# A change to a kernel

A Trainium2 kernel in raw Bass. Each change is traced through the code before it is run; then its result is given, and at the end why.

## The inputs

From the reference program:

~~~python
D_MODEL = 1024
BATCH = 1
SEQ = 2048
DEPTH = 1
DEC_BATCH = 1
DEC_SEQ = 32
PAST_LEN = 2048
CHUNK = 64
CONV_DIM = D_MODEL // 2
CONV_W = 3
N_HEADS = 8
HEAD_DIM = 64
ATT_DIM = N_HEADS * HEAD_DIM
QBLOCK = 128
FORGET_BIAS = 2.0
LN_EPS = 1e-5
ALPHA = (2.0 * DEPTH) ** 0.25
BETA = (8.0 * DEPTH) ** -0.25
IN_COLS = 4 * CONV_DIM + 3 * ATT_DIM + N_HEADS + ATT_DIM + 2 * D_MODEL
kernel_name = "hybrid_shortconv_fox_stream_step"
_drawn_inputs = setup_inputs
def setup_inputs(seed: int = 0) -> dict:
    key = jax.random.key(seed)
    ks = jax.random.split(key, 18)
    n = jax.random.normal
    f32 = jnp.float32
    return {
        "x_prompt": n(ks[0], (BATCH, SEQ, D_MODEL), f32),
        "x_sample": n(ks[1], (DEC_BATCH, DEC_SEQ, D_MODEL), f32),
        "cache_k": n(ks[2], (DEPTH, DEC_BATCH, PAST_LEN, N_HEADS, HEAD_DIM), f32),
        "cache_v": n(ks[3], (DEPTH, DEC_BATCH, PAST_LEN, N_HEADS, HEAD_DIM), f32),
        "cache_logf": jax.nn.log_sigmoid(FORGET_BIAS + n(ks[4], (DEPTH, DEC_BATCH, PAST_LEN, N_HEADS), f32)),
        "state_conv": n(ks[5], (DEPTH, DEC_BATCH, CONV_W - 1, CONV_DIM), f32),
        "ln_in_g": 1.0 + 0.02 * n(ks[6], (D_MODEL,), f32),
        "ln_in_b": 0.02 * n(ks[7], (D_MODEL,), f32),
        "w_in": n(ks[8], (DEPTH, D_MODEL, IN_COLS), f32) * D_MODEL ** -0.5,
        "b_f": FORGET_BIAS + 0.1 * n(ks[9], (DEPTH, N_HEADS), f32),
        "conv_w": n(ks[10], (DEPTH, CONV_W, CONV_DIM), f32) * CONV_W ** -0.5,
        "w_proj_a": n(ks[11], (DEPTH, CONV_DIM, D_MODEL), f32) * (CONV_DIM ** -0.5 * BETA),
        "w_proj_b": n(ks[12], (DEPTH, ATT_DIM, D_MODEL), f32) * (ATT_DIM ** -0.5 * BETA),
        "w_out": n(ks[13], (DEPTH, D_MODEL, D_MODEL), f32) * (D_MODEL ** -0.5 * BETA),
        "ln_g": 1.0 + 0.02 * n(ks[14], (DEPTH, D_MODEL), f32),
        "ln_b": 0.02 * n(ks[15], (DEPTH, D_MODEL), f32),
    }
def setup_inputs(seed=0):
    import zlib
    import numpy as np
    out = dict(_drawn_inputs(seed))
    spreads = {}
    factors = {'cache_k': 6.839,
     'cache_v': 5.028,
     'cache_logf': 8.0,
     'state_conv': 4.178,
     'ln_g': 2.875,
     'ln_b': 2.865}
    for name, (base, spread) in spreads.items():
        noise = np.random.default_rng([zlib.crc32(name.encode()), seed]).standard_normal(out[name].shape)
        drawn = base * np.exp(spread * noise) if base else spread * noise
        out[name] = __import__('jax').numpy.asarray(drawn.astype(out[name].dtype))
    for name, factor in factors.items():
        out[name] = (out[name] * factor).astype(out[name].dtype)
    return out
~~~

## The kernel

This version passes the check below. Parts that the changes do not touch are left out, as marked.

~~~python
from contextlib import ExitStack
import concourse.bass as bass
from concourse import mybir
F32 = mybir.dt.float32
F32R = mybir.dt.float32r
BF16 = mybir.dt.bfloat16
ALU = mybir.AluOpType
ACT = mybir.ActivationFunctionType
AX_X = mybir.AxisListType.X
P = 128
D = 1024
KT = D // P
SEQ = 2048
DEC = 32
PAST = 2048
T = SEQ + DEC
# ... lines 17 to 22 left out
ATT = H * HD
# ... lines 24 to 31 left out
MASKED = -1e30
CKW = SEQ + PAST + DEC
GT = 696
CK = GT // 2
NG = 3
HK = KT // 2
# ... lines 38 to 44 left out
NBLK = 6
# ... lines 46 to 50 left out
def build(nc, x_prompt, x_sample, cache_k, cache_v, cache_logf, state_conv, ln_in, w_tiles, w_f, b_f,
# ... lines 52 to 54 left out
    held = []
    def clear():
        nc.clear_and_free_semaphores(held)
# ... lines 58 to 61 left out
    s = dict(
# ... lines 63 to 65 left out
        zb=dram("silu_zb", (ATT, T)), g=dram("merge_gates", (2 * D, T)),
        yah=dram("ya_hi", (CONV, T)), yal=dram("ya_lo", (CONV, T)),
        ybh=dram("yb_hi", (ATT, T)), ybl=dram("yb_lo", (ATT, T)),
        ck=dram("forget_rows", (2, H, CKW)), sums=dram("sums", (H, SEQ)), rcps=dram("rcps", (H, SEQ)), mixed=dram("mixed", (D, T)),
        w_mixed=dram("w_mixed", (PER * len(MIXED), P, 2 * HK * P)),
    )
    g_out = [nc.alloc_semaphore(name=f"g_out{i}") for i in range(2)]
    lead = lead_tensors(nc)
# ... lines 74 to 80 stand in the diff
    def sb(name, shape, dt=F32):
        return ctx.enter_context(nc.sbuf_tensor(f"{tag}_{name}", shape, dt))
    def pb(name, shape=(P, 512), dt=F32):
        return ctx.enter_context(nc.psum_tensor(f"{tag}_{name}", list(shape), dt))
    def sem(name):
        held.append(nc.alloc_semaphore(name=f"{tag}_{name}"))
        return held[-1]
# ... lines 88 to 92 left out
    def __call__(self, name, shape, at, dt=F32):
# ... lines 94 to 96 left out
def lead_tensors(nc):
    sb, me = Place(nc, "at"), Stage()
    me.main = sb("main", [P, 2, 4, SEQ], 0, F32R)
    me.km = [sb(f"km{i}", [HD + 4, SEQ], (20480, 43072)[i], F32R) for i in range(2)]
    me.qm = [sb(f"qm{i}", [HD + 4, SEQ], (22528, 45120)[i], F32R) for i in range(2)]
    me.max_in1 = nc.alloc_semaphore(name="at_max_in1")
    me.eye = sb("eye", [P, P], 49216)
    me.eye_b = sb("eye_b", [P, P], 49472, BF16)
    me.mask_b = sb("mask_b", [P, P], 49536, BF16)
    me.piece_max = sb("piece_max", [P, NB, NQ], 49600)
    me.row_max = sb("row_max", [P, NB], 49664)
    me.neg_max = sb("neg_max", [P, 2 * NB], 49680, F32R)
    me.neg_rows = sb("neg_rows", [2 * NB, P], 49712)
# ... lines 110 to 116 left out
def norm_rows(n):
    return P if n % NBLK < NBLK - 1 else GT - (NBLK - 1) * P
# ... lines 119 to 128 left out
    at = LEAD_PER * (i - LEAD_AT)
    return range(at + first, at + last) if 0 <= at < NU else ()
def turn_uses():
    at, u = {}, 0
    for n in range(NBLK):
        for half in range(2):
# ... lines 135 to 137 left out
        for what, before in (("k", 2), ("v", 1)):
# ... lines 139 to 155 left out
def front(nc, held, s, g_out, lead, x_prompt, x_sample, ln_in, w_tiles, w_f, b_f, conv_w, cache_logf, state_conv, ident, causal,
          k_prompt, v_prompt, logf_prompt, conv_prompt, k_sample, v_sample, logf_sample, conv_sample):
    with ExitStack() as ctx:
        _, pb, sem = tools(nc, ctx, held, "fr")
        sb = Place(nc, "fr")
        scr = sb("scr", [P, 3 * D], 0)
        gain = sb("gain", [P, D], 3072)
        shift = sb("shift", [P, D], 4096)
# ... lines 164 to 166 left out
        s2 = sb("s2", [P, HK, P], 17936)
        U = sb("u", [P, GT + 2 * (CW - 1)], 18448)
        conv = sb("conv", [P, GT + CW - 1], 19152)
        u2 = sb("u2", [P, CK], 19856)
        ht = sb("ht", [P, KT, GT], 20480)
        xl = sb("xl", [P, NPRO, HK, CK], 26048, F32R)
        wq = sb("wq", [P, 2, NPRO, HK, P], 35792, F32R)
        oh = sb("oh", [P, 2, NBLK * P], 42960, F32R)
# ... lines 175 to 180 stand in the diff
        res = sb("res", [P, 2, 2, GT], 49872)
        u3 = sb("u3", [P, CK], 52656)
# ... lines 183 to 187 left out
        (km0, km1), (qm0, qm1), eye, eye_b, mask_b = lead.km, lead.qm, lead.eye, lead.eye_b, lead.mask_b
# ... lines 189 to 194 left out
        power, bias, last_c = small[:, 34:35], small[0:H, 35:36], small[0:H, 36:37]
        edge = small[:, 40:48].rearrange("p (j x) -> p j x", j=CONV // P)
        cw = small[:, 48:60].rearrange("p (j x) -> p j x", j=CONV // P)
        bank_a, bank_b, bank_c, bank_d = pb("a"), pb("b"), pb("c"), pb("d")
        tb = [pb(f"t{i}") for i in range(2)]
        fb = [pb(f"f{i}") for i in range(2)]
        wh, wl = wq[:, 0], wq[:, 1]
        x_slots = [scr[:, i * D:(i + 1) * D] for i in range(3)]
        first_slots = x_slots + [raw[1][:, i].rearrange("p k n -> p (k n)") for i in range(2)]
        first_slots.append(res[:, :, :, :].rearrange("p a b t -> p (a b t)")[:, 0:D])
# ... lines 205 to 210 stand in the diff
        stats_done, aggr_done, var_done, rstd_done, coef_done, xn_done, gained, h_done = (
            sem(x) for x in ("stats", "aggr", "var", "rstd", "coef", "xn", "gained", "h_done"))
        turned, t_read = sem("turned"), sem("t_read")
# ... lines 214 to 236 left out
        uses = turn_uses()
# ... lines 238 to 254 left out
        def x_row(n):
            return first_slots[n] if n < NBLK else x_slots[n % 3]
# ... lines 257 to 281 left out
        def _(sp):
            def load_x(n):
                at = GT * (n // NBLK) + P * (n % NBLK)
                rows, q = norm_rows(n), x_in[n % NBLK]
                if n >= NBLK:
                    before = n - NBLK if n < NBLK + 3 else n - 3
                    sp.wait_ge(h_out[before % NBLK], 16 * (before // NBLK) + 16)
                    sp.wait_ge(t_read, uses["norm", before, 1] + 1)
                if n < NG * NBLK - 1:
                    sp.dma_start(x_row(n)[0:rows], x_prompt[at:at + rows, :]).then_inc(q, 16)
                    return
                m = SEQ - at
                sp.dma_start(x_row(n)[0:m], x_prompt[at:SEQ, :]).then_inc(q, 16)
                sp.dma_start(x_row(n)[m:m + DEC], x_sample).then_inc(q, 16)
                sp.dma_start(x_row(n)[m + DEC:rows], x_sample[0:rows - m - DEC, :]).then_inc(q, 16)
# ... lines 297 to 303 stand in the diff
                    sp.wait_ge(*lo_ready(i - 2, 5))
                    sp.wait_ge(w_lo[2], i - 1)
                    if i - 2 < PER:
                        sp.wait_ge(*lo_ready(i - 2, 6))
                for x, t in enumerate(weight_tiles(i)):
                    half = slice(0 if x == 0 or i < PER else HK, KT)
                    sp.dma_start(raw[i % 2][:, x, half], w_tiles[t][:, half]).then_inc(raw_in[i % 2], 16)
# ... lines 311 to 314 left out
            def bring_w(i, idx):
# ... lines 316 to 318 left out
                sp.dma_start(wq[:, :, idx].bitcast(F32), s["w_mixed"][len(MIXED) * (i % PER) + MIXED.index(idx)]
                             .rearrange("p (a k n) -> p a k n", a=2, k=HK)).then_inc(w_back[idx], 16)
# ... lines 321 to 332 left out
            def rows_out(i, what, to, to_sample):
# ... lines 334 to 338 left out
                rest = min(GT, SEQ - at) - full
# ... lines 340 to 342 left out
            def v_split_out(i, n):
                g, ch = i // PER, channels(i)
                at, full = g * GT, (NBLK - 1) * P
                rest = min(GT, T - at) - full
# ... lines 347 to 353 left out
            def load_lead():
# ... lines 355 to 363 left out
                sp.dma_start(mask[:, :], causal).then_inc(lead_in, 16)
# ... lines 365 to 380 left out
            def load_lead_next():
                sp.wait_ge(lead_ones, 7)
                rows = slice(HD, 2 * HD)
                for to, of in ((km1[0:HD, :], s["kh"][rows, 0:SEQ]), (qm1[0:HD, :], s["qh"][rows, 0:SEQ]),
# ... lines 385 to 397 stand in the diff
            sp.dma_start(past_rows[:, :, :], cache_logf.rearrange("(b p) h -> p b h", p=P)).then_inc(past_in, 16)
            for n in range(NBLK):
                store_h(n)
                if n == 4:
                    for m in (3, 4):
                        sp.wait_ge(h_out[m], 16)
                    sp.wait_ge(turned, uses["norm", 4, 1] + 1)
                    load_w(1)
            for i in range(NSETS + 2):
# ... lines 407 to 461 left out
                if i % PER == 4 and i < NSETS:
# ... lines 463 to 468 left out
                    rest = n - full
# ... lines 470 to 511 left out
        def _(pe):
            def product(i, idx):
# ... lines 514 to 531 left out
                for k in range(HK):
                    first = idx in (0, 1, 4, 5) and k == 0
                    skip = not idx in (0, 1, 4, 5)
                    end = k == HK - 1
# ... lines 536 to 539 left out
            def turn_bank(u):
                if u >= 2:
                    pe.wait_ge(t_read, u - 1)
# ... lines 543 to 551 stand in the diff
                                            eye[0:rows, 0:rows])
                    last.then_inc(turned, 1)
            def turn_rows(what, i, x):
                for half in range(2):
                    to = turn_bank(uses[what, i, half])
                    for b in range(4 * half, min(4 * half + 4, NBLK)):
                        w = min(P, GT - b * P)
                        last = pe.transpose(to[0:w, (b % 4) * P:(b % 4 + 1) * P], res[:, i % 2, x, b * P:b * P + w],
                                            eye[:, :])
                    last.then_inc(turned, 1)
# ... lines 562 to 576 left out
            def lead_unit(u):
# ... lines 578 to 586 left out
                last = pe.matmul(bank[:, 0:w], qm0[0:HD + 2, i * P:(i + 1) * P], km0[0:HD + 2, c * QW:c * QW + w],
                                 start=True, stop=(c < i // 4))
# ... lines 589 to 595 stand in the diff
                live = i < NSETS
                if live:
# ... lines 598 to 654 left out
        def _(act):
            def high_w(i, idx):
                if i:
                    act.wait_ge(prod, done(i - 1, idx))
                if i and idx in MIXED:
                    act.wait_ge(w_kept[idx], 16 * i)
                if idx == 0:
                    act.wait_ge(raw_in[i % 2], 32 * (i // 2) + 32)
                if idx in (1, 3, 4, 6):
                    act.wait_ge(w_sum, 4 * i + {3: 1, 4: 2, 1: 3, 6: 4}[idx])
                act.activation(wh[:, idx], operand(i, idx), ACT.Copy).then_inc(w_hi[idx], 1)
            def high_x(g, k):
                if g:
                    act.wait_ge(prod, done(PER * g - 1, k))
                if k in (0, 2):
                    act.wait_ge(t_read, uses["norm", NBLK * g + (2 if g == 0 else NBLK - 1), 1] + 1)
                if k == 6:
                    act.wait_ge(t_read, uses["norm", NBLK * g + NBLK - 1, 1] + 1)
                if k in (1, 3, 4, 5):
                    act.wait_ge(x_sum, 4 * g + {3: 1, 4: 2, 1: 3, 5: 4}[k])
                act.activation(xh[:, k], x_source(k), ACT.Copy).then_inc(x_hi, 1)
            def evict_norm(n):
                rows, at = norm_rows(n), (n % NBLK) * P
                if n >= NBLK and n % NBLK == 0:
                    act.wait_ge(x_lo, NPRO * (n // NBLK))
                for half in range(2):
                    u = uses["norm", n, half]
                    act.wait_ge(turned, u + 1)
# ... lines 683 to 688 stand in the diff
                    act.wait_ge(ol_done, 4 * (i // 6) + 2)
                for half in range(2):
                    u = uses[what, i, half]
                    n = 4 if half == 0 else NBLK - 4
                    act.wait_ge(turned, u + 1)
                    to = rb[:, 4 * half:4 * half + n, :]
                    src = tb[u % 2][:, 0:n * P].rearrange("p (a c) -> p a c", a=n)
                    if half == 0:
                        act.activation(to, src, ACT.Copy).then_inc(t_read, 1)
                    else:
                        act.activation(to[:, 0:1], src[:, 0:1], ACT.Copy)
                        w = GT - (NBLK - 1) * P
                        act.activation(to[0:w, 1:2], src[0:w, 1:2], ACT.Copy).then_inc(t_read, 1)
            def normalise(n):
                r, b = slice(0, norm_rows(n)), n % 2
                act.wait_ge(coef_done, n + 1)
                act.activation(x_row(n)[r], x_row(n)[r], ACT.Identity, bias=nmr[r, b:b + 1],
                               scale=rstd[r, b:b + 1]).then_inc(xn_done, 1)
            def high_out(n, src):
                act.wait_ge(oh_out[n % 2], oh_before(n))
                act.activation(oh[:, n % 2, 0:GT], src, ACT.Copy).then_inc(oh_done, 1)
            def res_free(i):
                was = kind_of(i - 2)
                r = (i - 2) // 6
                if was == "G":
                    act.wait_ge(g_out[i % 2], 32 * r + 32)
# ... lines 715 to 717 left out
                if was == "KV":
                    act.wait_ge(ol_done, 4 * r + 1)
                    act.wait_ge(turned, uses["k", i - 2, 1] + 1)
# ... lines 721 to 724 left out
            def copy_p1(i):
                act.wait_ge(prod, done(i, 0))
# ... lines 727 to 741 stand in the diff
            high_x(0, 4)
            high_x(0, 1)
            high_w(0, 4)
            high_w(0, 1)
            high_w(0, 3)
            high_w(0, 5)
# ... lines 748 to 750 left out
            act.activation(wf[:, :, 0:H], wf32[:, :, :], ACT.Copy).then_inc(wf_hi, 1)
            for i in range(NSETS + 2):
# ... lines 753 to 805 left out
                if live and i % PER == 1:
                    act.wait_ge(x_lo, NPRO * g + (4 if g else 5))
                    act.wait_ge(x_sum, 4 * g + 4)
                    for c in range(2):
                        act.wait_ge(f_done, 2 * g + c + 1)
                        act.activation(fcum[:, c * CK:(c + 1) * CK], fb[c][32:32 + H, 0:CK], ACT.Copy).then_inc(zl_done, 1)
# ... lines 812 to 817 left out
                if live and i % PER == 4:
                    n = GT if g < NG - 1 else LAST_PROMPT
                    act.wait_ge(summed, g + 1)
                    act.activation(fz[:, 0:n].bitcast(F32R), fcum[:, 0:n], ACT.Copy, scale=-8.0).then_inc(fhi_done, 1)
                    u = uses["logf", g]
                    if g:
                        act.wait_ge(lr_out, 32 * g)
                    w = GT - (NBLK - 1) * P
                    full = (NBLK - 1) * H
                    act.wait_ge(turned, u + 1)
                    act.activation(lr[:, 0:NBLK - 1, :].rearrange("p a h -> p (a h)"), tb[u % 2][:, 0:full], ACT.Copy)
# ... lines 829 to 835 stand in the diff
                        act.wait_ge(turned, u + 1)
                        act.activation(past_c[:, q * 512:(q + 1) * 512], tb[u % 2][0:H, :], ACT.Copy).then_inc(t_read, 1)
                if i == 2 * PER + 10:
                    for half in range(2):
# ... lines 840 to 844 left out
                        act.activation(past_h[half][:, :].bitcast(F32R), past_c[:, at], ACT.Copy, scale=-8.0).then_inc(past_hi, 1)
                if i == 2 * PER + 12:
                    act.wait_ge(summed, NG + 1)
                    tail = slice(LAST_PROMPT, LAST_VALID)
                    act.activation(fz[:, tail].bitcast(F32R), fcum[:, tail], ACT.Copy, scale=-8.0).then_inc(fhi_done, 1)
# ... lines 850 to 862 left out
                if live and i % PER == 2:
# ... lines 864 to 866 left out
                    act.activation(fe, fe, ACT.Exp, scale=-1.0).then_inc(soft, 1)
                    act.wait_ge(soft, 3 * g + 2)
                    act.activation(fe, fe, ACT.Ln, bias=1.0).then_inc(soft, 1)
        @block.vector
        def _(dve):
            def stat(n):
                r, b = slice(0, norm_rows(n)), n % 2
                x = x_row(n)[r]
                dve.wait_ge(x_in[n % NBLK], x_in_total(n))
                dve.bn_stats(stats[r, b, 0:6], x[:, 0:512])
                dve.bn_stats(stats[r, b, 6:12], x[:, 512:1024]).then_inc(stats_done, 1)
                dve.wait_ge(stats_done, n + 1)
                dve.bn_aggr(mv[r, b, :], stats[r, b, :]).then_inc(aggr_done, 1)
                dve.wait_ge(aggr_done, n + 1)
                dve.tensor_scalar(var[r, b:b + 1], mv[r, b, 1:2], EPS, None, ALU.add).then_inc(var_done, 1)
            def coef(n):
                r, b = slice(0, norm_rows(n)), n % 2
                dve.wait_ge(rstd_done, n + 1)
                dve.tensor_scalar(nmr[r, b:b + 1], mv[r, b, 0:1], rstd[r, b:b + 1], -1.0, ALU.mult, ALU.mult)\
                   .then_inc(coef_done, 1)
# ... lines 887 to 896 stand in the diff
                dve.tensor_tensor(operand(i, 3), operand(i, 0), operand(i, 4), ALU.subtract).then_inc(w_sum, 1)
                dve.tensor_tensor(operand(i, 4), operand(i, 4), operand(i, 5), ALU.add).then_inc(w_sum, 1)
# ... lines 899 to 944 left out
            def frames(i):
# ... lines 946 to 966 left out
                dve.tensor_scalar(conv[:, 0:L], U[:, 0:L], cw[:, j, 0:1], None, ALU.mult).then_inc(conv_done, 1)
            def taps(i):
                j, r, g = KINDS[i % PER][1], i // 6, i // PER
                L = GT if g < NG - 1 else GT + CW - 1
                for x in range(1, CW):
                    dve.wait_ge(conv_done, 3 * r + x)
                    dve.scalar_tensor_tensor(out=conv[:, 0:L], in0=U[:, x:x + L], scalar=cw[:, j, x:x + 1],
                                             in1=conv[:, 0:L], op0=ALU.mult, op1=ALU.add).then_inc(conv_done, 1)
            def gated(i):
# ... lines 976 to 979 left out
                if g < NG - 1:
                    dve.tensor_tensor(y, y, conv[:, 0:GT], ALU.mult).then_inc(y1_done, 1)
                else:
                    n = LAST_PROMPT
                    dve.tensor_tensor(y[:, 0:n], y[:, 0:n], conv[:, 0:n], ALU.mult)
                    dve.tensor_tensor(y[:, n:GT], y[:, n:GT], conv[:, n + 2:GT + 2], ALU.mult).then_inc(y1_done, 1)
                dve.wait_ge(y1_done, r + 1)
                dve.tensor_tensor(y, y, res[:, b, 0, :], ALU.mult).then_inc(y2_done, 1)
            dve.memset(U[:, 0:CW - 1], 0.0).then_inc(edge_done, 1)
            dve.memset(ones[:, :], 1.0).then_inc(edge_done, 1)
            dve.memset(wf[:, 0:HK, :].bitcast(F32), 0.0).then_inc(zeroed, 1)
# ... lines 991 to 1003 stand in the diff
                dve.tensor_tensor(upper[:, :, AH], upper[:, :, AH], tmp[1], ALU.subtract).then_inc(x_sum, 1)
            def second_sum(i):
# ... lines 1006 to 1009 left out
                dve.tensor_tensor(u2[:, :], bank_b[:, 0:CK], p1[:, :], ALU.add).then_inc(u2_done, 1)
# ... lines 1011 to 1017 left out
            dve.wait_ge(t_read, uses["norm", NBLK - 1, 1] + 1)
# ... lines 1019 to 1031 left out
            for i in range(NSETS + 2):
# ... lines 1033 to 1166 left out
                if i == 2 * PER + 11:
                    dve.wait_ge(past_sum, 4)
                    tail = slice(LAST_PROMPT, LAST_VALID)
                    dve.tensor_tensor_scan(fcum[:, tail], ones[:, 0:1].broadcast_to([H, DEC]), flf[:, tail], past_c[:, PAST - 1:PAST],
                                           ALU.mult, ALU.add).then_inc(summed, 1)
                if i == 2 * PER + 13:
                    dve.wait_ge(summed, NG + 1)
                    for half in range(2):
                        dve.wait_ge(past_hi, half + 1)
                        at = slice(half * PAST // 2, (half + 1) * PAST // 2)
                        dve.scalar_tensor_tensor(out=past_c[:, at].bitcast(F32R), in0=past_c[:, at], scalar=-8.0,
                                                 in1=past_h[half][:, :], op0=ALU.mult, op1=ALU.subtract)
                    dve.wait_ge(fhi_done, NG + 1)
                    tail = slice(LAST_PROMPT, LAST_VALID)
                    dve.scalar_tensor_tensor(out=fe[:, tail].bitcast(F32R), in0=fcum[:, tail], scalar=-8.0, in1=fz[:, tail],
                                             op0=ALU.mult, op1=ALU.subtract).then_inc(past_lo, 2)
        @block.gpsimd
        def _(pool):
# ... lines 1185 to 1205 stand in the diff
                pool.memset(t[HD:HD + 4, :].bitcast(F32), 1.0).then_inc(lead_ones, 1)
            pool.wait_ge(lead_ones, 2)
# ... lines 1208 to 1220 left out
def project(pe, out, parts):
    for i, (w_hi, w_lo, x_hi, x_lo) in enumerate(parts):
        pe.matmul(out, w_hi, x_hi, start=(i == 0), stop=False)
# ... lines 1224 to 1235 stand in the diff
            att.sync(sp, sam)
            tail_loads(sp, s, att, sam, mrg, out)
        @block.tensor
        def _(pe):
            att.tensor(pe)
            sam.tensor(pe, mrg)
            mrg.tensor(pe)
            out.tensor(pe)
        @block.scalar
        def _(act):
            att.scalar(act)
            sam.scalar(act, mrg)
            mrg.scalar(act, out)
            out.scalar(act)
        @block.vector
        def _(dve):
            att.vector(dve, sam)
            sam.vector(dve, mrg)
            mrg.vector(dve, out)
            out.vector(dve)
        @block.gpsimd
        def _(pool):
            att.gpsimd(pool, sam)
            sam.gpsimd(pool)
            out.gpsimd(pool)
def prompt_attention(nc, held, s, g_out, lead, causal):
    st_ = Stage()
    with ExitStack() as ctx:
        _, pb, sem = tools(nc, ctx, held, "at")
        sb = Place(nc, "at")
# ... lines 1266 to 1279 left out
        eye, eye_b, mask_b = lead.eye, lead.eye_b, lead.mask_b
# ... lines 1281 to 1288 left out
        const_in, ones_set = sem("const_in"), sem("ones_set")
# ... lines 1290 to 1299 left out
        maxed, split, turned, rows_done = sem("maxed"), sem("split"), sem("turned"), sem("rows_done")
# ... lines 1301 to 1321 left out
        st_.eye, st_.mask, st_.eye_b = eye, mask, eye_b
# ... lines 1323 to 1503 left out
        def vector(dve, sam):
# ... lines 1505 to 1511 left out
            def unit(h, u, bank):
# ... lines 1513 to 1518 left out
                else:
                    dve.tensor_tensor_reduce(out=bank[:, 0:width], in0=bank[:, 0:width], in1=wide_mask[:, QW - width:QW],
                                             scale=1.0, scalar=-3e38, op0=ALU.add, op1=ALU.max,
# ... lines 1522 to 1567 left out
        def scale(pool, h, b, q):
# ... lines 1569 to 1581 left out
        st_.scale, st_.gate, st_.lower = scale, gate, lower
# ... lines 1583 to 1599 left out
def sample_attention(nc, held, s, att, cache_k, cache_v, blocks):
    me = Stage()
    with ExitStack() as ctx:
        _, pb, sem = tools(nc, ctx, held, "sa")
        sb = Place(nc, "sa")
# ... lines 1605 to 1639 left out
        row_max, shift, sums, rcp = (small[:, 10 + 2 * i:12 + 2 * i] for i in range(4))
# ... lines 1641 to 1644 left out
        eye, eye_b = att.eye, att.eye_b
# ... lines 1646 to 1650 left out
        turned, k_hi_done, k_lo_done, v_hi_done, v_lo_done = (
            sem("turned"), sem("k_hi"), sem("k_lo"), sem("v_hi"), sem("v_lo"))
# ... lines 1653 to 1657 left out
            sem("rows"), sem("y_turned"), sem("y"), sem("yh"), sem("yl"))
        me.NP, me.ND = NP, ND
        me.scored, me.v_lo_done, me.out = scored, v_lo_done, out
        me.turned, me.all_values = turned, (pv_done, NT)
        me.turns_read, me.rows_read, me.gates_done = (pl_done, NT), (rows_done, 2), (y_done, 4)
# ... lines 1663 to 1707 left out
        me.clear_queries, me.masks, me.early_loads, me.key_loads = clear_queries, masks, early_loads, key_loads
        me.load_v, me.load_new_v, me.store_y = load_v, load_new_v, store_y
# ... lines 1710 to 1730 left out
        def scalar(act, mrg):
# ... lines 1732 to 1737 left out
            def exps(c):
                for g in range(2):
                    act.activation(probs[:, g, piece(c)], probs[:, g, piece(c)], ACT.Exp, scale=SCALE,
                                   bias=shift[:, g:g + 1]).then_inc(exped, 1)
# ... lines 1742 to 1928 left out
        me.tensor, me.scalar, me.vector, me.gpsimd = tensor, scalar, vector, gpsimd
    return me
def merge(nc, held, s, g_out, att, sam, wpa_tiles, wpb_tiles):
    me = Stage()
    with ExitStack() as ctx:
        _, pb, sem = tools(nc, ctx, held, "mg")
        sb = Place(nc, "mg")
# ... lines 1936 to 1938 left out
        at = {(0, "yah"): 22528, (0, "yal"): 44096, (0, "ybh"): 45760, (0, "ybl"): 47424}
# ... lines 1940 to 1954 left out
        w_hi_done, w_lo_done, proj_done = sem("w_hi"), sem("w_lo"), sem("proj")
# ... lines 1956 to 1961 left out
        me.IT, me.NT, me.chunk_done = IT, NT, chunk_done
        me.all_gated, me.all_added, me.all_split = (gated, NT * IT), (added, NT * IT), (w_lo_done, 4 * NT)
        me.gated, me.added = gated, added
        me.m_out = m_out
        def load_w(sp, t, b):
            n = 4 * t + b
            if n >= 2:
                sp.wait_ge(w_lo_done, n - 1)
            for x, tiles in enumerate((wpa_tiles, wpb_tiles)):
                sp.dma_start(raw[b % 2][:, x * YT:(x + 1) * YT], tiles[n]).then_inc(w_in[b % 2], 16)
# ... lines 1972 to 1991 left out
        me.load_w, me.load_y, me.load_gates, me.step, me.items, me.names = load_w, load_y, load_gates, step, items, names
        def high_w(act, t, b):
            n = 4 * t + b
            act.wait_ge(w_in[b % 2], 32 * (n // 2) + 32)
            if n in (2, 3):
                act.wait_ge(*sam.all_values)
            if n == 3:
                act.wait_ge(sam.scored, 2 * sam.NP + 2)
            if t:
                act.wait_ge(proj_done, IT * t - 3 + b)
            act.activation(w_hi[b][:, :, :], raw[b % 2][:, :, :], ACT.Copy).then_inc(w_hi_done, 1)
# ... lines 2003 to 2006 left out
        me.high_w, me.low_w = high_w, low_w
# ... lines 2008 to 2034 left out
        def item(pe, t, n, b):
            c = IT * t + 4 * n + b
            if n == 0:
                pe.wait_ge(w_lo_done, 4 * t + b + 1)
# ... lines 2039 to 2052 left out
        me.item = item
        def tensor(pe):
            for t in range(NT):
                for n, b in items:
                    if t or n or b:
# ... lines 2058 to 2064 stand in the diff
        sb = Place(nc, "ln")
        N = NB + 1
# ... lines 2067 to 2072 stand in the diff
        m_hi = [sb(f"m_hi{i}", [P, KT, P], (30720, 32768, 38912, 40960)[i], F32R) for i in range(4)]
        m_lo = [sb(f"m_lo{i}", [P, KT, P], (31744, 33792, 39936, 41984)[i], F32R) for i in range(4)]
        h = [sb(f"h{i}", [P, D], (23552, 35840)[i]) for i in range(2)]
        y = [sb(f"y{i}", [P, D], 36864 + i * D) for i in range(2)]
        small = sb("small", [P, 64], 49216)
        stats = small[:, 0:24].rearrange("p (b x) -> p b x", b=2)
        mv = small[:, 24:28].rearrange("p (b x) -> p b x", b=2)
        var, rstd, power = small[:, 28:30], small[:, 30:32], small[:, 34:35]
# ... lines 2081 to 2086 stand in the diff
        y_out = [sem(f"y_out{i}") for i in range(2)]
        w_hi_done, w_lo_done, m_hi_done, m_lo_done, proj_done = (
            sem("w_hi"), sem("w_lo"), sem("m_hi"), sem("m_lo"), sem("proj"))
        summed, stats_done, aggr_done, mv_done, rstd_done, gained, y_done = (
            sem(x) for x in ("summed", "stats", "aggr", "mv", "rstd", "gained", "y"))
        me.LOW_AT = [(1, 0), (1, 2), (2, 0), (2, 1), (2, 3), (3, 0), (3, 1), (3, 3)]
# ... lines 2093 to 2095 left out
        def load_w(sp, k):
            if k < 2:
                sp.wait_ge(*mrg.all_split)
            else:
                sp.wait_ge(w_lo_done, k - 1)
            sp.dma_start(raw[k % 2][:, :], w_out[k * P:(k + 1) * P, :]).then_inc(w_in[k % 2], 16)
        def load_consts(sp):
# ... lines 2103 to 2108 stand in the diff
            else:
                sp.wait_ge(m_lo_done, t - 1)
# ... lines 2111 to 2126 left out
        def store(sp, t):
            sp.wait_ge(y_done, t + 1)
            rows = rows_of(t)
            sp.dma_start(y_sample if t == NB else y_prompt[t * P:(t + 1) * P, :], y[t % 2][0:rows]).then_inc(y_out[t % 2], 16)
        me.load_w, me.load_consts, me.load_m, me.load_h = load_w, load_consts, load_m, load_h
# ... lines 2132 to 2140 left out
        me.sync = sync
        def high_w(act, k):
            act.wait_ge(w_in[k % 2], 16 * (k // 2) + 16)
            act.wait_ge(*mrg.chunk_done(0 if k < 2 else 1 if k < 5 else 2))
            act.activation(w_hi[k][:, :], raw[k % 2][:, :], ACT.Copy).then_inc(w_hi_done, 1)
# ... lines 2146 to 2153 left out
        me.high_w, me.low_w, me.low = high_w, low_w, low
# ... lines 2155 to 2174 left out
        def scalar(act):
            def high(t):
# ... lines 2177 to 2184 left out
                act.activation(m_hi[t % 4][:, :, 0:rows], m[t % 2][:, :, 0:rows], ACT.Copy).then_inc(m_hi_done, 1)
            for t in range(4):
                high(t)
            for t in range(N):
# ... lines 2189 to 2194 stand in the diff
                dve.scalar_tensor_tensor(out=y[b][r, cols], in0=h[b][r, cols], scalar=ALPHA, in1=banks[t % 4][r, cols],
                                         op0=ALU.mult, op1=ALU.add).then_inc(summed, 1)
# ... lines 2197 to 2200 left out
            def norm(t, pieces):
# ... lines 2202 to 2205 left out
                dve.tensor_scalar(var[r, b:b + 1], mv[r, b, 1:2], EPS, None, ALU.add).then_inc(mv_done, 1)
                dve.scalar_tensor_tensor(out=y[b][r], in0=y[b][r], scalar=mv[r, b, 0:1], in1=gain[r, :],
                                         op0=ALU.subtract, op1=ALU.mult).then_inc(gained, 1)
                dve.wait_ge(gained, t + 1)
                dve.wait_ge(rstd_done, t + 1)
                dve.scalar_tensor_tensor(out=y[b][r], in0=y[b][r], scalar=rstd[r, b:b + 1], in1=shift[r, :],
                                         op0=ALU.mult, op1=ALU.add).then_inc(y_done, 1)
            for t in (2, 3):
# ... lines 2214 to 2221 stand in the diff
                    total(t, 0, slice(0, D), range(2))
                    if t + 4 < N:
# ... lines 2224 to 2227 left out
                norm(t, 1 if t < N - 1 else 2)
# ... lines 2229 to 2236 left out
        me.tensor, me.scalar, me.vector, me.gpsimd = tensor, scalar, vector, gpsimd
    return me
def tail_loads(sp, s, att, sam, mrg, out):
# ... lines 2240 to 2278 left out
    for n, b in mrg.items:
        mrg.step(sp, 1, n, b)
        if (n, b) == (0, 1):
            out.load_w(sp, 0)
            out.load_w(sp, 1)
        if (n, b) == (1, 0):
            out.load_consts(sp)
            out.load_h(sp, 0)
        if (n, b) in out.LOW_AT and out.LOW_AT.index((n, b)) + 2 < KT:
# ... lines 2288 to 2293 stand in the diff
    out.sync(sp)
def kernel(**inputs):
# ... lines 2296 to 2301 left out
    at = [x + P * j for j in range(4) for x in (xa, c, za, b)]
# ... lines 2303 to 2307 left out
    feed = dict(
        x_prompt=a["x_prompt"][0], x_sample=a["x_sample"][0],
        cache_k=a["cache_k"][0, 0].reshape(PAST, ATT), cache_v=a["cache_v"][0, 0].reshape(PAST, ATT),
        cache_logf=a["cache_logf"][0, 0], state_conv=a["state_conv"][0, 0].T,
        ln_in=np.stack([a["ln_in_g"], a["ln_in_b"]]), w_tiles=tiles(w, at),
        w_f=w[:, f:f + H].reshape(KT, P, H).transpose(1, 0, 2), b_f=a["b_f"][0].reshape(H, 1),
        conv_w=a["conv_w"][0].reshape(CW, CONV // P, P).transpose(2, 1, 0), wpa_tiles=tiles(a["w_proj_a"][0], every), wpb_tiles=tiles(a["w_proj_b"][0], every),
        w_out=a["w_out"][0], ln_out=np.stack([a["ln_g"][0], a["ln_b"][0]]),
        ident=np.eye(P, dtype=np.float32), causal=np.tril(np.full((P, P), MASKED, np.float32), -1),
        blocks=np.tile(np.repeat(np.eye(H, dtype=np.float32), DEC, axis=1), (2, 1)),
    )
    feed = {n: np.ascontiguousarray(x) for n, x in feed.items()}
    shapes = dict(
        y_prompt=(SEQ, D), y_sample=(DEC, D), k_prompt=(SEQ, ATT), v_prompt=(SEQ, ATT), logf_prompt=(SEQ, H),
# ... lines 2322 to 2335 left out
~~~

## The check

Each version is built for the chip and then run in the instruction-level simulator with its race detector on. The run must end, and the outputs must be finite and agree with the reference within bounds. A version can fail by a data race, a semaphore race, a deadlock, NaN or inf, wrong values, a read of memory that it has not written, or a refusal by the build. The simulator fills memory that was never written with NaN and refuses most reads of bytes that still belong to an earlier tile.

## Change 1, to the kernel above

~~~diff
--- before.py
+++ after.py
@@ -74,7 +74,7 @@
     front(nc, held, s, g_out, lead, x_prompt, x_sample, ln_in, w_tiles, w_f, b_f, conv_w, cache_logf, state_conv, ident, causal,
           k_prompt, v_prompt, logf_prompt, conv_prompt, k_sample, v_sample, logf_sample, conv_sample)
     clear()
-    rest(nc, held, s, g_out, lead, cache_k, cache_v, causal, blocks, wpa_tiles, wpb_tiles, w_out, ln_out, y_prompt, y_sample)
+    rest(nc, held, s, g_out, lead, cache_k, cache_v, causal, blocks, wpa_tiles, wpb_tiles, w_out, ln_in, ln_out, y_prompt, y_sample)
     held.extend(g_out + [lead.max_in1])
     clear()
 def tools(nc, ctx, held, tag):
@@ -175,6 +175,8 @@
         ol = sb("ol", [P, 2, NBLK * P], 44496, F32R)
         rb = sb("rb", [P, NBLK, P], 48080)
         p1 = sb("p1", [P, CK], 48848)
+        ln_rows = sb("ln_rows", [2 * KT, P], 49344)
+        ln_cols = sb("ln_cols", [P, 2 * KT], 53088)
         lr = sb("lr", [P, NBLK, H], 49344)
         wf32 = sb("wf32", [P, KT, H], 49392)
         past_rows = sb("past_rows", [P, NB, H], 49472)
@@ -205,6 +207,7 @@
         tmp = [scr[:, i * HK * CK:(i + 1) * HK * CK].rearrange("p (k t) -> p k t", k=HK) for i in range(2)]
         fz, fe, flf, fcum = (scr[0:H, i * GT:(i + 1) * GT] for i in range(4))
         const_in, gate_in, wf_in, past_in = sem("const_in"), sem("gate_in"), sem("wf_in"), sem("past_in")
+        cols_turned, cols_done, low_read = sem("cols_turned"), sem("cols_done"), sem("low_read")
         zeroed, wf_hi, wf_lo = sem("zeroed"), sem("wf_hi"), sem("wf_lo")
         x_in = [sem(f"x_in{i}") for i in range(NBLK)]
         h_out = [sem(f"h_out{i}") for i in range(NBLK)]
@@ -297,7 +300,10 @@
             def store_h(n):
                 at = GT * (n // NBLK) + P * (n % NBLK)
                 rows = min(norm_rows(n), T - at)
-                sp.wait_ge(h_done, n + 1)
+                if n < NBLK:
+                    sp.wait_ge(xn_done, n + 1)
+                else:
+                    sp.wait_ge(h_done, n - NBLK + 1)
                 sp.dma_start(s["h"][at:at + rows, :], x_row(n)[0:rows]).then_inc(h_out[n % NBLK], 16)
             def load_w(i):
                 if i >= 2:
@@ -385,13 +391,14 @@
                                (km1[HD:HD + 2, :], s["ck"][:, 1:2, 0:SEQ].rearrange("a h t -> a (h t)"))):
                     sp.dma_start(to.bitcast(F32), of).then_inc(lead.max_in1, 16)
             load_x(0)
-            load_x(1)
+            sp.dma_start(eye[:, :], ident).then_inc(const_in, 16)
+            sp.dma_start(ln_rows[:, :], ln_in.rearrange("a (k p) -> (a k) p", p=P)).then_inc(const_in, 16)
+            for n in range(1, NBLK):
+                load_x(n)
+            load_w(0)
             sp.dma_start(gain[:, :], ln_in[0:1, :].broadcast_to([P, D])).then_inc(gate_in, 16)
             sp.dma_start(shift[:, :], ln_in[1:2, :].broadcast_to([P, D])).then_inc(gate_in, 16)
-            sp.dma_start(eye[:, :], ident).then_inc(const_in, 16)
-            for n in range(2, NBLK):
-                load_x(n)
-            load_w(0)
+            sp.wait_ge(cols_turned, 1)
             sp.dma_start(wf32[:, :, :], w_f).then_inc(wf_in, 16)
             sp.dma_start(bias[:, :], b_f).then_inc(wf_in, 16)
             sp.dma_start(cw[:, :, :], conv_w).then_inc(wf_in, 16)
@@ -543,9 +550,17 @@
                 return tb[u % 2]
             def turn_norm(n):
                 rows = norm_rows(n)
-                pe.wait_ge(h_done, n + 1)
+                if n < NBLK:
+                    pe.wait_ge(xn_done, n + 1)
+                else:
+                    pe.wait_ge(h_done, n - NBLK + 1)
                 for half in range(2):
-                    to = turn_bank(uses["norm", n, half])
+                    u = uses["norm", n, half]
+                    if n < NBLK and half == 0:
+                        pe.wait_ge(low_read, n)
+                        to = tb[u % 2]
+                    else:
+                        to = turn_bank(u)
                     for k in range(HK):
                         at = (half * HK + k) * P
                         last = pe.transpose(to[:, k * P:k * P + rows], x_row(n)[0:rows, at:at + P],
@@ -589,7 +604,8 @@
                 if c == i // 4:
                     last = pe.matmul(bank[:, w - P:w], mask_b[:, :], eye_b[:, :], start=False, stop=True)
                 last.then_inc(unit_done, 1)
-            pe.wait_ge(const_in, 16)
+            pe.wait_ge(const_in, 32)
+            pe.transpose(bank_a[:, 0:2 * KT], ln_rows[:, :], eye[0:2 * KT, 0:2 * KT]).then_inc(cols_turned, 1)
             for n in range(NBLK):
                 turn_norm(n)
             for i in range(NSETS + 2):
@@ -683,6 +699,16 @@
                     act.activation(ht[:, half * HK:(half + 1) * HK, at:at + rows],
                                    tb[u % 2][:, :].rearrange("p (k t) -> p k t", k=HK)[:, :, 0:rows], ACT.Copy)\
                        .then_inc(t_read, 1)
+            def evict_upper(n):
+                rows, at = norm_rows(n), n * P
+                u = uses["norm", n, 1]
+                act.wait_ge(turned, u + 1)
+                for k in range(HK, KT):
+                    if k == KT - 1:
+                        act.wait_ge(low_read, n + 1)
+                    last = act.activation(ht[:, k, at:at + rows], tb[u % 2][:, (k - HK) * P:(k - HK) * P + rows], ACT.Identity,
+                                          bias=ln_cols[:, KT + k:KT + k + 1], scale=ln_cols[:, k:k + 1])
+                last.then_inc(t_read, 2)
             def evict_rows(what, i, turn):
                 act.wait_ge(rb_out, rb_total(turn))
                 if what == "k":
@@ -727,15 +753,17 @@
                 if i:
                     act.wait_ge(u3_done, i)
                 act.activation(p1[:, :], bank_a[:, 0:CK], ACT.Copy).then_inc(p1_done, 1)
-            for n in range(NBLK):
+            normalise(0)
+            act.wait_ge(cols_turned, 1)
+            act.activation(ln_cols[:, :], bank_a[:, 0:2 * KT], ACT.Copy).then_inc(cols_done, 1)
+            act.wait_ge(cols_done, 1)
+            for n in range(1, NBLK):
                 normalise(n)
-                if n >= 2:
-                    evict_norm(n - 2)
+                evict_upper(n - 1)
             high_x(0, 0)
+            high_w(0, 0)
+            evict_upper(NBLK - 1)
             high_x(0, 2)
-            evict_norm(NBLK - 2)
-            evict_norm(NBLK - 1)
-            high_w(0, 0)
             high_w(0, 2)
             copy_p1(0)
             high_x(0, 3)
@@ -829,7 +857,7 @@
                     act.activation(lr[0:w, NBLK - 1, :], tb[u % 2][0:w, full:full + H], ACT.Copy).then_inc(t_read, 1)
                 if i in (2 * PER + 6, 2 * PER + 7):
                     if i == 2 * PER + 6:
-                        act.wait_ge(h_done, NG * NBLK)
+                        act.wait_ge(h_done, (NG - 1) * NBLK)
                     for half in range(2):
                         q = 2 * (i - 2 * PER - 6) + half
                         u = uses["past", q]
@@ -887,10 +915,19 @@
             def times_gain(n):
                 r = slice(0, norm_rows(n))
                 dve.wait_ge(xn_done, n + 1)
+                if n == NBLK:
+                    dve.wait_ge(gate_in, 32)
                 dve.tensor_tensor(x_row(n)[r], x_row(n)[r], gain[r, :], ALU.mult).then_inc(gained, 1)
-                if n >= NBLK:
-                    dve.wait_ge(gained, n + 1)
-                    dve.tensor_tensor(x_row(n)[r], x_row(n)[r], shift[r, :], ALU.add).then_inc(h_done, 1)
+                dve.wait_ge(gained, n - NBLK + 1)
+                dve.tensor_tensor(x_row(n)[r], x_row(n)[r], shift[r, :], ALU.add).then_inc(h_done, 1)
+            def evict_lower(n):
+                rows, at = norm_rows(n), n * P
+                u = uses["norm", n, 0]
+                dve.wait_ge(turned, u + 1)
+                for k in range(HK):
+                    last = dve.tensor_scalar(ht[:, k, at:at + rows], tb[u % 2][:, k * P:k * P + rows], ln_cols[:, k:k + 1],
+                                             ln_cols[:, KT + k:KT + k + 1], ALU.mult, ALU.add)
+                last.then_inc(low_read, 1)
             def sums_w(i):
                 dve.wait_ge(raw_in[i % 2], 32 * (i // 2) + 32)
                 dve.wait_ge(*lo_ready(i, 0))
@@ -991,13 +1028,16 @@
             dve.memset(wf[:, HK:KT, :].bitcast(F32), 0.0).then_inc(zeroed, 1)
             stat(0)
             coef(0)
-            dve.wait_ge(gate_in, 32)
-            for n in range(NBLK):
-                if n + 1 < NBLK:
-                    stat(n + 1)
-                times_gain(n)
-                if n + 1 < NBLK:
-                    coef(n + 1)
+            for n in range(1, NBLK):
+                stat(n)
+                if n == 2:
+                    dve.wait_ge(cols_done, 1)
+                if n >= 2:
+                    evict_lower(n - 2)
+                coef(n)
+            evict_lower(NBLK - 2)
+            evict_lower(NBLK - 1)
+            dve.wait_ge(low_read, NBLK)
             def last_sum(g):
                 dve.wait_ge(*x_ready(g, 2))
                 dve.wait_ge(x_sum, 4 * g + 3)
@@ -1185,21 +1225,13 @@
             def inverse_std(n):
                 r, b = slice(0, norm_rows(n)), n % 2
                 pool.wait_ge(var_done, n + 1)
+                if n >= 2:
+                    pool.wait_ge(xn_done, n - 1)
                 pool.tensor_tensor(rstd[r, b:b + 1], var[r, b:b + 1], power[r, :], ALU.pow).then_inc(rstd_done, 1)
-            def add_shift(n):
-                r = slice(0, norm_rows(n))
-                pool.wait_ge(gained, n + 1)
-                pool.tensor_tensor(x_row(n)[r], x_row(n)[r], shift[r, :], ALU.add).then_inc(h_done, 1)
             pool.memset(power[:, :], -0.5).then_inc(zeroed, 1)
             pool.memset(rb[:, NBLK - 1, :], 0.0).then_inc(zeroed, 1)
             pool.wait_ge(zeroed, 4)
-            inverse_std(0)
-            pool.wait_ge(gate_in, 32)
-            for n in range(NBLK):
-                if n + 1 < NBLK:
-                    inverse_std(n + 1)
-                add_shift(n)
-            for n in range(NBLK, NG * NBLK):
+            for n in range(NG * NBLK):
                 inverse_std(n)
             pool.wait_ge(x_lo, NPRO * NG)
             for t in (km0, qm0):
@@ -1224,12 +1256,12 @@
         pe.matmul(out, w_hi, x_lo, start=False, stop=False)
         last = pe.matmul(out, w_lo, x_hi, start=False, stop=(i == len(parts) - 1))
     return last
-def rest(nc, held, s, g_out, lead, cache_k, cache_v, causal, blocks, wpa_tiles, wpb_tiles, w_out, ln_out, y_prompt, y_sample):
+def rest(nc, held, s, g_out, lead, cache_k, cache_v, causal, blocks, wpa_tiles, wpb_tiles, w_out, ln_in, ln_out, y_prompt, y_sample):
     with ExitStack() as ctx:
         att = prompt_attention(nc, held, s, g_out, lead, causal)
         sam = sample_attention(nc, held, s, att, cache_k, cache_v, blocks)
         mrg = merge(nc, held, s, g_out, att, sam, wpa_tiles, wpb_tiles)
-        out = output_norm(nc, held, s, mrg, w_out, ln_out, y_prompt, y_sample)
+        out = output_norm(nc, held, s, mrg, w_out, ln_in, ln_out, y_prompt, y_sample)
         block = ctx.enter_context(nc.Block())
         @block.sync
         def _(sp):
@@ -2058,7 +2090,7 @@
                         item(pe, t, n, b)
         me.tensor, me.scalar, me.vector = tensor, scalar, vector
     return me
-def output_norm(nc, held, s, mrg, w_out, ln_out, y_prompt, y_sample):
+def output_norm(nc, held, s, mrg, w_out, ln_in, ln_out, y_prompt, y_sample):
     me = Stage()
     with ExitStack() as ctx:
         _, pb, sem = tools(nc, ctx, held, "ln")
@@ -2067,6 +2099,7 @@
         w_hi = [sb(f"w_hi{k}", [P, D], 44096 if k == 0 else 46144 if k == 1 else (k - 2) * 2 * D, F32R) for k in range(KT)]
         w_lo = [sb(f"w_lo{k}", [P, D], 45120 if k == 0 else 22528 if k == 1 else (k - 2) * 2 * D + D, F32R) for k in range(KT)]
         raw = [sb(f"w{i}", [P, D], (26624, 29696)[i]) for i in range(2)]
+        in_gain, in_shift = sb("in_gain", [P, D], 26624), sb("in_shift", [P, D], 29696)
         gain = sb("gain", [P, D], 47168)
         shift = sb("shift", [P, D], 48192)
         m = [sb(f"m{i}", [P, KT, P], 12288 + i * D) for i in range(2)]
@@ -2081,6 +2114,7 @@
         pairs = [pb(f"b{i}", (P, D)) for i in (0, 3, 2, 1)]
         banks = [pairs[0], pairs[3], pairs[2], pairs[1]]
         const_in, aux = sem("const_in"), sem("aux")
+        in_gate, in_gained, in_shifted = sem("in_gate"), sem("in_gained"), sem("in_shifted")
         w_in = [sem(f"w_in{i}") for i in range(2)]
         m_in = [sem(f"m_in{i}") for i in range(2)]
         h_in = [sem(f"h_in{i}") for i in range(2)]
@@ -2103,6 +2137,11 @@
             sp.wait_ge(*mrg.chunk_done(0))
             sp.dma_start(gain[:, :], ln_out[0:1, :].broadcast_to([P, D])).then_inc(const_in, 16)
             sp.dma_start(shift[:, :], ln_out[1:2, :].broadcast_to([P, D])).then_inc(const_in, 16)
+        def load_in_gate(sp):
+            sp.wait_ge(w_lo_done, KT)
+            sp.dma_start(in_gain[:, :], ln_in[0:1, :].broadcast_to([P, D])).then_inc(in_gate, 16)
+            sp.dma_start(in_shift[:, :], ln_in[1:2, :].broadcast_to([P, D])).then_inc(in_gate, 16)
+        me.load_in_gate = load_in_gate
         def load_m(sp, t):
             if t < 2:
                 sp.wait_ge(*mrg.chunk_done(2 + t))
@@ -2189,6 +2228,15 @@
                 if t + 4 < N:
                     high(t + 4)
         def vector(dve):
+            def input_gate(t):
+                n = min(P, GT - t * P)
+                if n <= 0:
+                    return
+                b = t % 2
+                dve.tensor_tensor(h[b][0:n], h[b][0:n], in_gain[0:n, :], ALU.mult).then_inc(in_gained, 1)
+                dve.wait_ge(in_gained, t + 1)
+                dve.tensor_tensor(h[b][0:n], h[b][0:n], in_shift[0:n, :], ALU.add).then_inc(in_shifted, 1)
+                dve.wait_ge(in_shifted, t + 1)
             def total(t, part, cols, parts):
                 b, r = t % 2, slice(0, rows_of(t))
                 dve.wait_ge(proj_done, t + part + 1)
@@ -2214,8 +2262,10 @@
                 low(dve, t)
             dve.wait_ge(aux, 1)
             dve.wait_ge(const_in, 32)
+            dve.wait_ge(in_gate, 32)
             for t in range(N):
                 dve.wait_ge(h_in[t % 2], 16 * (t // 2) + 16)
+                input_gate(t)
                 if t >= 2:
                     dve.wait_ge(y_out[t % 2], 16 * (t // 2))
                 if t < N - 1:
@@ -2288,6 +2338,8 @@
             out.load_w(sp, out.LOW_AT.index((n, b)) + 2)
         if n == 4 and b < 2:
             out.load_m(sp, b)
+        if (n, b) == (4, 1):
+            out.load_in_gate(sp)
     out.load_m(sp, 2)
     out.load_m(sp, 3)
     out.load_h(sp, 1)
~~~

### Trace

1. The hunks in order.
- `rest(...)` also receives `ln_in`.
- Front gains `ln_rows` [16,128] at 49344 and `ln_cols` [128,16] at 53088.
- Front gains semaphores `cols_turned`, `cols_done`, `low_read`.
- `store_h` and `turn_norm` wait on `xn_done` for n<6, else on `h_done` counted from block 6. Half 0 for n<6 waits on `low_read`.
- SP prologue: `ident` and `ln_rows` come early on `const_in`, `gain`/`shift` later, then a wait on `cols_turned`.
- PE: `const_in` 32, then a transpose into `bank_a`.
- ACT: `evict_upper`, a new prologue order, and an `h_done` wait of 12.
- DVE: `times_gain` adds the shift for n>=6, `evict_lower` is new, the prologue is rewritten.
- Pool: `add_shift` goes, and `inverse_std` waits on `xn_done`.
- Output: `in_gain` 26624, `in_shift` 29696, `load_in_gate`, `input_gate`.

2. Do the new buffers overlap live bytes? Offsets are words. `ln_rows` covers 49344..49472. `eye` ends at 49216+128=49344, and `past_rows` starts at 49472. It overlaps `lr` (49344..49392) and `wf32` (49392..49456). `wf32` is loaded after `sp.wait_ge(cols_turned, 1)`, which the reading transpose increments. `lr` is written by ACT at i%PER==4, after ACT's own `cols_turned` wait. `ln_cols` ends at 53104, below 208 KiB = 53248 words. `u3` ends at 53004. The declarations after `u3` are left out, so a neighbour there cannot be checked.

3. Is the column form right? `a (k p) -> (a k) p` gives row a*8+k, and strides 1024 and 128 merge. The transpose takes [16,128] with a 16x16 identity to [128,16]: column k is gain k, column 8+k is shift k. Both evictions use `ln_cols[:, k:k+1]` as multiplier and `KT + k` as addend. PE waits for 32, the sum of both `const_in` DMAs, so no partial count is used by the printed wait. ACT copies `bank_a` and waits on `cols_done` before using it as scale and bias; DVE waits on `cols_done` at n==2, before `evict_lower(0)`. The Trainium skill's VectorE page says a same-engine read of a fresh per-partition scalar can be stale without a semaphore, and that a ScalarE accumulator output used as the next `scale` is too; here the wait is present. `bank_a` is next needed by a product, which depends on `high_w`/`high_x`, later in ACT's queue than its copy.

4. Transpose banks. Norm uses are 2n and 2n+1, so half 0 is in `tb[0]` and half 1 in `tb[1]`. n=0: neither waits effectively. n=1: half 0 waits `low_read`>=1 (`evict_lower(0)`); half 1 is u=3 and waits `t_read`>=2, given by `evict_upper(0)`. n=5: `low_read`>=5, `t_read`>=10. After that u=12 needs `t_read`>=11, reached only at 12, and the last operation of `evict_upper(5)` follows `wait_ge(low_read, 6)`, so `tb[0]` is free too. For n<6 DVE reads only `tb[0]` and ACT only `tb[1]`, so no bank is shared by two readers there. No collision.

5. Does +2 on `t_read` let anyone through early? Waits are `uses["norm", n, 1] + 1`: 2, 4, 6, 12. Each even value means block n's upper half finished and its lower half was waited for. `high_x(0,0)` waits for 6, so blocks 0..2, columns 0..384, cover CK=348. While it reads, `evict_lower(4)` and `(5)` write columns 512 and up. DVE waits for `low_read` 6 and `t_read` 12 before its sums. Closed.

6. Deadlock in the prologue? DVE: stat 0, coef 0, stat 1, coef 1, stat 2, `cols_done`, lower 0, coef 2. ACT: normalise 0, columns, normalise 1, upper 0, normalise 2. Upper 0 needs `low_read` 1, from lower 0, which needs `turned` 1, from PE after `xn_done` 1. Coef 2 needs `rstd_done` 3, and Pool needs `xn_done` 1. At n=3, lower 1 needs `turned` 3, from `xn_done` 2 and `low_read` 1; normalise 3 then follows. At the end upper 4 needs lower 4, after coef 5, with PE needing `xn_done` 5 and `low_read` 4. Upper 5 follows with `xn_done` 6. `high_w(0,0)` before upper 5 needs only `raw_in[0]` 32, from two DMAs that SP issues before its `cols_turned` wait. That wait needs only `const_in`. No cycle.

7. Two-slot statistics. `rstd[b]` for n is rewritten after `xn_done` n-1, so normalise(n-2) has read it, and coef(n-2) preceded that. `nmr[b]` is rewritten by coef(n) after `rstd_done` n+1, hence after the same `xn_done`. `var[b]` is rewritten by stat(n) after coef(n-1), later than Pool's read for n-2. The removed `times_gain` wait is therefore replaced by Pool's. `mv` is covered by the `aggr_done` wait.

8. Counts of `gained` and `h_done`. n=6: `gained` becomes 1, wait 1, `h_done` 1, and consumers wait n-6+1=1. n=17: 12, 12. ACT's wait is (3-1)*6=12, reachable. `gate_in` 32 is waited for by DVE at n==6, its first use of `gain`. Any `h_done` wait in left-out lines cannot be read.

9. Row slots. `load_x(6)` waits for `h_out[0]` 16 and `t_read` 2, so the store and PE's reads of slot 0 are over. `load_w(1)` waits for stores 3 and 4 and `turned` 10. The stores read normalised rows after `xn_done`, and no DVE or Pool gain or shift write follows for n<6.

10. Is the stored h corrected exactly where needed? Blocks 0..5 cover rows 0..695. `input_gate` has n=128 for t=0..4, n=min(128,696-640)=56 at t=5, and returns at t=6 because n=-72. Rows 696 on carry gain and shift already. The mult, wait, add, wait sequence precedes `total`; counts run t+1 for t=0..5. The other readers of `s["h"]`, if any, are in left-out lines.

11. `in_gain`/`in_shift` alias the two `raw` buffers exactly. SP waits for `w_lo_done` 8 first, and low follows high for each k. Can this block SP? The last `load_w` (k=7) goes at `LOW_AT` index 5, item (3,0); the last low is listed at (3,3). SP waits at (4,1), after all those steps. Its earlier `load_m(1)` already waits on chunk 3. Nothing SP issues later appears necessary for (3,3); `mrg.step` itself is left out. Other output tensors near: h0 23552..24576, m_hi0 from 30720; in_shift ends at 30720. No overlap. DVE waits `in_gate` 32, both DMAs.

12. No printed fault remains. The riskiest access is DVE's and ACT's split writing of `ht`, read later under one `t_read` count; `act.wait_ge(low_read, n + 1)` before the increment of 2 closes it. The residual risk is unseen neighbours of `ln_cols` and left-out waits on renumbered semaphores. The forecast is a pass.

Verdict before the run: it passes the check (chance of passing: 84 in 100).

### Result

The version passed the check. It also gave the right result on a Trainium2 chip.

## Why change 1 passed

A near version failed with a data race:

~~~text
RaceCondition: Single-core race (core 0)
WRITE(fr_small_86) without proper synchronization with prior op READ(fr_small_86) which is Activation instruction #1, but this WRITE is only synchronized with Activation instructions through #0.
Prior Instruction I-9285 : ACT Activation wait:S[fr_coef]>=1 out=[dt.float32@fr_scr_61_set:[[3072, 128], [1, 1024]]] in=[dt.float32@fr_scr_61_set:[[3072, 128], [1, 1024]], dt.float32@fr_small_86_set+32:[[64, 128], [1, 1]], dt.float32@fr_small_86_set+30:[[64, 128], [1, 1]], 0] func=ActivationFunctionType.Identity  update:S[fr_xn]++1
[cut]
~~~

From that version to this one:

~~~diff
--- before.py
+++ after.py
@@ -1226,4 +1226,6 @@
                 r, b = slice(0, norm_rows(n)), n % 2
                 pool.wait_ge(var_done, n + 1)
+                if n >= 2:
+                    pool.wait_ge(xn_done, n - 1)
                 pool.tensor_tensor(rstd[r, b:b + 1], var[r, b:b + 1], power[r, :], ALU.pow).then_inc(rstd_done, 1)
             pool.memset(power[:, :], -0.5).then_inc(zeroed, 1)
~~~

Removing `times_gain` from the first six blocks endangered the two-slot statistics. `rstd` is indexed by `n % 2`, so `inverse_std(2)` rewrites the column that `normalise(0)` reads as `scale=rstd[r, b:b + 1]`. In the passing kernel DVE ran `times_gain(0)`, with `dve.wait_ge(xn_done, n + 1)`, before `stat(2)`. `var_done` therefore told Pool, through DVE, that the read was over. Here `stat(2)` follows `coef(1)` with no `xn_done` wait, and `var_done` 3 orders nothing after ACT. The lines that keep it right are `if n >= 2:` and `pool.wait_ge(xn_done, n - 1)`.

The near version differs only by those two lines. Its message names the prior READ of `fr_small_86` as Activation #1, waiting for `fr_coef` at 1 and updating `fr_xn`, which is `normalise(0)`. The writer is cut off; likely it is Pool's `ALU.pow` into `rstd`. The other candidate, `coef(2)` writing `nmr`, comes after `evict_lower(0)`, whose `turned` wait follows PE's `xn_done` wait. The rule comes from the code and the message: a slot's rewrite must be ordered after its last reader on the other engine.

The trace in hindsight. The forecast was right. Step 7 decided it: it names the removed `times_gain` wait and Pool's new one as its replacement. Step 5 is false in part: "While it reads, `evict_lower(4)` and `(5)` write columns 512 and up". ACT runs `evict_upper(4)` before `high_x(0, 0)` and there waits for `low_read` 5, so `evict_lower(4)` is finished; only `evict_lower(5)`, columns 640 to 695, can overlap, and the closure stands. Step 12 ranked the split writing of `ht` as riskiest; the near run shows the `rstd` slot was. Step 4's use numbers and the raw-tile count in step 6 rested on left-out lines. The pass settles the doubts about neighbours of `ln_cols`, renumbered waits in left-out lines and other readers of `s["h"]`, for the checker.

To carry over. When a change deletes an instruction between two stages of a double-buffered statistic, list the waits it carried and check for each engine that rewrites a slot that it still waits, directly or through another engine, for the last reader of that slot.
